# A change to a kernel

A Trainium2 kernel in raw Bass. Each change is traced through the code before it is run; then its result is given, and at the end why.

## The inputs

From the reference program:

~~~python
D_MODEL = 1024
BATCH = 1
SEQ = 512
DEPTH = 2
N_META = 16
ROPE_THETA = 500000.0
EPS = 1e-6
Q_BLOCK = 128
CHUNK = 128
NEG = -1e30
MLA_HEADS = 8
MLA_NOPE = 64
MLA_ROPE = 32
MLA_QK = MLA_NOPE + MLA_ROPE
MLA_V = 64
MLA_Q_RANK = 384
MLA_KV_RANK = 256
SSD_HEADS = 8
SSD_HEAD_DIM = 64
SSD_INNER = SSD_HEADS * SSD_HEAD_DIM
SSD_GROUPS = 2
SSD_STATE = 64
SSD_CONV = 5
SSD_CONV_CH = SSD_INNER + 2 * SSD_GROUPS * SSD_STATE
DIFF_HEADS = 4
DIFF_QK = 64
DIFF_V = 2 * DIFF_QK
DIFF_ROPE = DIFF_QK // 4
MLSTM_HEADS = 4
MLSTM_QK = 64
MLSTM_V = 128
D_MIX = MLA_HEADS * MLA_V + SSD_INNER + DIFF_HEADS * DIFF_V + MLSTM_HEADS * MLSTM_V
D_FF = -(-8 * D_MODEL // (3 * 256)) * 256
IN_COLS = sum(IN_SPLITS)
kernel_name = 'hybrid_mla_ssd_diff_mlstm_encoder'
~~~

The reference program's inputs, by name, type and shape:

~~~text
x: float32 [1, 512, 1024]
meta_tokens: float32 [16, 1024]
attn_norm_g: float32 [2, 1024]
w_in: float32 [2, 1024, 5056]
mla_q_norm_g: float32 [2, 384]
mla_kv_norm_g: float32 [2, 256]
mla_w_uq: float32 [2, 384, 768]
mla_w_ukv: float32 [2, 256, 1024]
mla_q_head_g: float32 [2, 96]
mla_k_head_g: float32 [2, 96]
mla_out_g: float32 [2, 512]
ssd_conv_w: float32 [2, 5, 768]
ssd_conv_b: float32 [2, 768]
ssd_dt_bias: float32 [2, 2, 8]
ssd_a_log: float32 [2, 2, 8]
ssd_d: float32 [2, 8]
ssd_norm_g: float32 [2, 512]
diff_q_head_g: float32 [2, 64]
diff_k_head_g: float32 [2, 64]
diff_lambda: float32 [2, 4, 64]
diff_out_g: float32 [2, 128]
mlstm_i_bias: float32 [2, 2, 4]
mlstm_f_bias: float32 [2, 2, 4]
mlstm_out_g: float32 [2, 128]
w_out: float32 [2, 2048, 1024]
ffn_norm_g: float32 [2, 1024]
w_ffn_in: float32 [2, 1024, 5632]
w_ffn_out: float32 [2, 2816, 1024]
~~~

## The kernel

This version passes the check below. Parts that the changes do not touch are left out, as marked.

~~~python
from contextlib import ExitStack
import numpy as np
import concourse.bass as bass
from concourse import mybir
FP32 = mybir.dt.float32
FP32R = mybir.dt.float32r
BF16 = mybir.dt.bfloat16
ALU = mybir.AluOpType
ACT = mybir.ActivationFunctionType
AX = mybir.AxisListType
DEPTH, D_MODEL, N_META, SEQ = 2, 1024, 16, 512
EPS, NEG = 1e-6, -1e30
P = 128
T = N_META + SEQ
HALF = T // 2
KD = D_MODEL // P
TILES = [(i * P, min(P, T - i * P)) for i in range(-(-T // P))]
NT = len(TILES)
WIDE = NT * P
MLA_H, MLA_NOPE, MLA_ROPE, MLA_V = 8, 64, 32, 64
MLA_QK = MLA_NOPE + MLA_ROPE
MLA_ROWS = MLA_NOPE + 48
Q_RANK, KV_RANK = 384, 256
SSD_H, SSD_P, SSD_G, SSD_N, TAPS = 8, 64, 2, 64, 5
DIFF_H, DIFF_QK, DIFF_V, DIFF_ROPE = 4, 64, 128, 16
ML_H, ML_QK, ML_V = 4, 64, 128
D_FF = 2816
KF = D_FF // P
KM = 16
XS, BM, CM, MISC, ZT, MO, DQ, DK, MQ, MK, MV, CQ, CKV, DV = 0, 4, 5, 6, 7, 11, 15, 19, 23, 25, 27, 31, 34, 36
N_IN = 40
G_TWO, G_SSD, G_ML = 7, 15, 27
TILE_AT = [*range(0, DQ), *range(MQ, CQ), *range(DQ, MQ), *range(CQ, N_IN)]
POS = {t: s for s, t in enumerate(TILE_AT)}
SLOT = KD * P
# ... lines 36 to 38 left out
N_SLOT = S_FOUT + 3 * KD
# ... lines 40 to 46 left out
PIECES = 4
TILE_ORDER = (2, 1, 3, 0, 4)
N_STATE = NT - 1
NDEC = 2 * SSD_H + 2 * ML_H
C_ML, C_DT, C_NM = 2 * SSD_H, NDEC, NDEC + 2 * SSD_H
NCOL = C_NM + 2 * ML_H
NVC = NDEC + NCOL
V_COL, C_COL, M_COL = 0, NDEC, NDEC + C_NM
Q_ROWS, K_SSD, K_ML = 32, 10, 20
# ... lines 56 to 60 left out
    at, out = 0, {}
# ... lines 62 to 68 left out
PARAM, N_PARAM = layout([("attn_g", KD), ("ffn_g", KD), ("q_g", 3), ("kv_g", 2), ("qh_g", 1), ("kh_g", 1), ("mla_out_g", 4),
# ... lines 70 to 77 left out
N_TURN = N_ATT_M + DIFF_U
NORMS = (("z", 0, 4), ("d", 0, 1), ("d", 1, 1), ("d", 2, 1), ("d", 3, 1), ("q", 0, 3), ("d", 4, 1), ("d", 5, 1), ("kv", 0, 2),
# ... lines 80 to 96 stand in the diff
    for slot, what, k in jobs:
        out.setdefault(slot, []).append((what, k))
# ... lines 99 to 108 left out
ML_PLAN = plan([(44, "spread", 0), (45, "spread", 1), (52, "state", 0), (53, "spread", 2), (54, "state", 1), (55, "spread", 3), (56, "state", 2),
                (58, "state", 3)]
               + [(54 + 8 * n + at, what, n) for n in range(NT) for at, what in ((0, "weigh"), (3, "forward"), (6, "backward"))]
               + [(slot, "norm", j) for j, slot in enumerate(NORM_AT)]
               + [(slot - 2, "square", (j, 0)) for j, slot in enumerate(NORM_AT) if NORMS[j][2] == 1]
# ... lines 114 to 119 stand in the diff
TR_X, TR_MV, TR_OM, TR_DV = range(0, 4 * NT, NT)
class Signal:
    def __init__(self, sem, per):
        self.sem, self.per = sem, per
    def at(self, layer, k):
        return layer * self.per + k
def trunk(nc, x_t, w_stream, w_heads, params, consts, out):
    ctx = ExitStack()
    with ctx:
        def sb(name, shape, dtype=FP32):
            return ctx.enter_context(nc.sbuf_tensor(name, shape, dtype))
        def overlaid(name, shape, dtype, at):
            return nc.alloc_sbuf_tensor_at(name, shape, dtype, offset=at)
        def signal(name, per):
            return Signal(ctx.enter_context(nc.semaphore(name)), per)
        h = sb("h", [P, KD, T])
        proj_at = nc.sbuf_base
        proj = sb("proj", [P, N_IN * T])
# ... lines 138 to 144 left out
        w_head = overlaid("w_head", [P, 4, SLOT], FP32, parts_at)
# ... lines 146 to 150 left out
        sq = sb("sq", [P, 2, T])
        rstd = sb("rstd", [P, T])
        rstd2 = sb("rstd2", [P, T])
        ebuf = sb("ebuf", [P, 2, T])
        mbuf = sb("mbuf", [P, 2, WIDE])
        qh = sb("qh", [P, 2, WIDE])
# ... lines 157 to 167 left out
        par = sb("par", [P, DEPTH, N_PARAM])
        sums = sb("sums", [P, 4])
        negmax = sb("negmax", [P, 2])
        rowmax = sb("rowmax", [P, 2])
        rsum = sb("rsum", [P, 2])
        ea = sb("ea", [P, 1])
        lam_p = sb("lam_p", [P, 2, DIFF_QK])
        lam_s = sb("lam_s", [P, 2])
# ... lines 176 to 181 stand in the diff
        hs = sb("hs", [P, 4 * NT])
        pb = ctx.enter_context(nc.psum_tensor("pb", [P, 8, 512], FP32))
        def C(name, rows_=slice(0, P)):
            return con[rows_, CONST[name][0]:CONST[name][1]]
        def par_at(layer, name, i=0, n=1, rows_=slice(0, P)):
            a = PARAM[name][0] + i
            return par[rows_, layer, a:a + n]
        def tile_of(buf, k, a=0, b=T, rows_=slice(0, P)):
            return buf[rows_, k * T + a:k * T + b]
        def halves(ap):
            return ap.rearrange("p (a b) -> p a b", b=HALF)
        def pair(p, rows_=slice(0, P)):
            return pb[rows_, 2 * p:2 * p + 2, 0:HALF]
# ... lines 195 to 237 left out
        MIXED = [ZT + f for f in range(4)] + [MO + f for f in range(4)] + [CQ + f for f in range(4)] + [DV + f for f in range(4)]
# ... lines 239 to 247 left out
        def k_head(hd):
            return (kh[:, 0, :], kh[:, 1, :], tile_of(proj, CM))[hd % 3]
        def q_tiles(layer):
            return TILES if layer < DEPTH - 1 else [(N_META + i * P, P) for i in range(SEQ // P)]
        def n_q(layer):
            return len(q_tiles(layer))
# ... lines 254 to 261 left out
        def query_sums(layer, rows_=slice(0, P)):
# ... lines 263 to 283 left out
        def out_mla(hd):
            own, _ = head_rows(hd)
# ... lines 286 to 288 left out
        def dense_part(layer, u):
            if u < n_q(layer):
                return 0, value_part(u) if layer < DEPTH - 1 else ((0, 2), (2, 4), (4, 6), (6, 8))[u]
            hp, at = (u - 2) // n_q(layer), (u - 2) % n_q(layer)
# ... lines 293 to 297 left out
        def out_part(layer, i):
# ... lines 299 to 316 stand in the diff
                    value(k)
        def prepare(prep, layer, n):
            hd, i = n // n_q(layer), n % n_q(layer)
# ... lines 320 to 326 stand in the diff
                return 2 + (g + 1) % 2
            if G_SSD <= g < G_ML:
# ... lines 329 to 346 left out
        par_in = signal("par_in", 0)
# ... lines 348 to 350 left out
        head_in = [signal(f"head_in{s}", 1) for s in range(4)]
        lead_ready = signal("lead_ready", N_SLOT)
        split = signal("split", N_SLOT)
        mixed_lead = signal("mixed_lead", KM - 1)
        mixed = signal("mixed", KM)
# ... lines 356 to 364 left out
        sq_ready = signal("sq_ready", N_SQ)
        sq_used = signal("sq_used", N_SQ)
        rs_ready = signal("rs_ready", N_RS)
        log_ready = signal("log_ready", N_RS)
        rs_used = signal("rs_used", US_OD + DIFF_H)
# ... lines 370 to 378 left out
        rows_ready = signal("rows_ready", 1)
# ... lines 380 to 415 left out
        c_ps = signal("c_ps", N_STATE)
# ... lines 417 to 424 left out
        nd_scaled = signal("nd_scaled", 2 * NT)
# ... lines 426 to 432 stand in the diff
        osq = signal("osq", NT)
# ... lines 434 to 436 left out
        v_ps = signal("v_ps", NT)
# ... lines 438 to 445 stand in the diff
        r_ready = signal("r_ready", N_ATT_M + DIFF_U)
# ... lines 447 to 460 left out
        pool_chain = signal("pool_chain", 0)
# ... lines 462 to 464 left out
        def _(sp):
            sp.dma_start(raw[:, 0, :], w_stream[0, :, :]).then_inc(loaded[0].sem, 16)
            sp.dma_start(par[:, 0, 0:KD], params[:, 0, 0:KD]).then_inc(gain_in.sem, 16)
            for k in range(KD):
                sp.dma_start(h[:, k, :], x_t[:, k, :]).then_inc(x_in[k].sem, 16)
# ... lines 470 to 475 stand in the diff
                l, s = r // N_RAW, r % N_RAW
                return (v_ps.sem, v_ps.at(l, NT)) if s == N_IN else (split.sem, split.at(l, s + 1 if s < N_IN else s))
# ... lines 478 to 480 left out
            for n in range(DEPTH * N_RAW):
                l, s = n // N_RAW, n % N_RAW
                if n < RAW:
                    continue
                sp.wait_ge(*released(n - RAW))
                sp.dma_start(raw[:, n % RAW, :], w_stream[streamed(n), :, :]).then_inc(loaded[n % RAW].sem, 16)
# ... lines 487 to 493 stand in the diff
            sp.wait_ge(stored.sem, 16 * KD)
        @block.gpsimd
        def _(pool):
            def clear(s):
                for buf in ((), (), (mbuf[:, :, :], cols[:, :, :]), (), (v_tok[:, :],), (qh[:, :, :],), (o_tok[:, :, :], rows2))[s]:
                    nc.gpsimd.memset(buf, 0.0).then_inc(cleared.sem, 1)
            def rest(l, s):
# ... lines 501 to 503 left out
                nc.gpsimd.tensor_tensor(parts[:, n % PARTS, 1, :], w, parts[:, n % PARTS, 0, :].bitcast(FP32),
                                        ALU.subtract).then_inc(split.sem, 1)
            chained = [0]
            def link(ins):
                chained[0] += 1
# ... lines 509 to 516 stand in the diff
                link(nc.gpsimd.tensor_tensor(rstd[first, :], buf[second, :], C("sin_m", second), ALU.mult))
# ... lines 518 to 523 stand in the diff
                src = mixed_source(k)[:, cut]
                nc.gpsimd.tensor_scalar(lead, src, 1.0, None, ALU.mult).then_inc(mixed_lead.sem, 1)
                pool.wait_ge(mixed_lead.sem, mixed_lead.at(l, k + 1))
                nc.gpsimd.tensor_tensor(other, src, lead.bitcast(FP32), ALU.subtract).then_inc(mixed.sem, 1)
            def tables():
                pool.wait_ge(table_in.sem, 16)
                nc.gpsimd.tensor_copy(near[:, 0, :], C("ident"))
                nc.gpsimd.tensor_copy(near[:, 1, :], con[:, mask_at:mask_at + P])
                nc.gpsimd.tensor_copy(near[:, 2, :], con[:, mask_at + 5 * P:mask_at + 6 * P]).then_inc(near_ready.sem, 1)
            def permutations(l):
# ... lines 534 to 538 left out
                for table, own in ((perm_c, C("lin_rs")), (perm_2, lin2[:, :])):
                    to = by_quadrant(table)
# ... lines 541 to 544 left out
                to = perm_v.rearrange("p j (q r) -> p j q r", r=Q_ROWS)
# ... lines 546 to 549 left out
            def ssd_spread(l, k):
# ... lines 551 to 556 left out
                buf = mbuf if k % 2 else ebuf
# ... lines 558 to 614 left out
            def ml_sum(l, n):
# ... lines 616 to 618 left out
                nc.gpsimd.tensor_tensor(o, o, kh[:, 1, 0:4 * (ML_V + 1)].rearrange("p (h v) -> p h v", v=ML_V + 1)[:, :, 0:ML_V],
                                        ALU.add).then_inc(o_ready.sem, 1)
            def cosines(l, j):
                t = NORMS[j][1]
                pool.wait_ge(swapped.sem, swapped.at(l, t + 1))
                nc.gpsimd.tensor_tensor(tile_of(proj, DQ + t), tile_of(proj, DQ + t), C("cos_d"), ALU.mult).then_inc(qcos.sem, 1)
            def ml_job(l, what, n):
                if what == "spread":
                    ml_spread(l, n)
                elif what == "backward":
# ... lines 629 to 634 stand in the diff
                    if l == 0 and s < 7:
                        clear(s)
                    if l == 0 and s == 3:
                        tables()
                    if s == MISC + 2:
                        permutations(l)
                    if MO + 1 <= s < MO + 5:
                        f = s - MO - 1
                        pool.wait_ge(o_tanh.sem, o_tanh.at(l, f + 1))
                        nc.gpsimd.tensor_scalar(tile_of(proj, MO + f), tile_of(proj, MO + f), 0.5, 0.5,
                                                ALU.mult, ALU.add).then_inc(o_sig.sem, 1)
# ... lines 646 to 653 left out
                pool.wait_ge(roped.sem, roped.at(l, 8))
                link(nc.gpsimd.memset(rstd[64:96, :], 0.0))
                link(nc.gpsimd.memset(v_parts[:, NT - 1, :].bitcast(FP32), 0.0))
# ... lines 657 to 675 stand in the diff
                        pool.wait_ge(rs_used.sem, rs_used.at(l, US_OA + 1))
                        for k in range(KD, KD + 4):
                            mixed_split(l, k)
                    if S_OUT1 + 4 <= s < S_OUT2 - 1:
                        f = s - S_OUT1 - 4
                        pool.wait_ge(rs_used.sem, rs_used.at(l, US_OD + f + 1))
                        mixed_split(l, KD + 4 + f)
        @block.tensor
        def _(pe):
            def product(p, lhs_t, rhs, start, stop, rows_=slice(0, P)):
                for a in range(2):
                    last = nc.tensor.matmul(pb[rows_, 2 * p + a, 0:HALF], lhs_t, rhs[:, a * HALF:(a + 1) * HALF],
                                            start=start, stop=stop)
                return last
            def norm_sum(l, s0, n, p, rows_=slice(0, P), ones="ones"):
                for k in range(n):
                    pe.wait_ge(sq_ready.sem, sq_ready.at(l, s0 + k + 1))
                    product(p, C(ones, rows_), sq[rows_, (s0 + k) % 2, :], k == 0, k == n - 1).then_inc(sq_used.sem, 1)
            def added_norm_sum(l, s0, n, p):
                pe.wait_ge(sq_used.sem, sq_used.at(l, s0 + n - 1))
                product(p, C("ones"), sq[:, (s0 + n - 1) % 2, :], True, True).then_inc(sq_used.sem, 1)
            def residual_sum(l, count):
                pe.wait_ge(added.sem, added.at(l, count * KD))
                product(0, C("ones"), rstd2, True, True).then_inc(res_sum.sem, 1)
# ... lines 700 to 935 left out
            def ml_outputs(l, n, d):
# ... lines 937 to 941 left out
                if k is not None:
                    pe.wait_ge(c_ready.sem, c_ready.at(l, k + 1))
                    for hd in range(ML_H):
                        own, c = head_rows(hd)[0], (hd // 2) * (ML_V + 1)
# ... lines 946 to 971 left out
            for l in range(DEPTH):
# ... lines 973 to 1011 left out
                pe.wait_ge(rs_used.sem, rs_used.at(l, 11))
                def v_product(i):
# ... lines 1014 to 1016 left out
                    for c in range(2):
# ... lines 1018 to 1031 stand in the diff
                        pe.wait_ge(head_in[1 + hd // UQ_HEADS].sem, 16 * (l + 1))
                    if stage in (0, 1):
                        w = w_head[:, 1 + hd // UQ_HEADS, :]
                        o = (hd % UQ_HEADS) * 3 * MLA_ROWS
                        for c in ((0,), (1, 2))[stage]:
                            last = product(p, w[:, o + c * MLA_ROWS:o + (c + 1) * MLA_ROWS], tile_of(proj, CQ + c), c == 0, c == 2, rws)
# ... lines 1038 to 1057 stand in the diff
                    pe.wait_ge(p_ready.sem, p_ready.at(l, n_att_m(l) + 2 * u))
                    a, w = q_tiles(l)[i]
                    for b in range(2):
                        for m in range(2):
                            r = slice(64 * m, 64 * m + 64)
                            last = nc.tensor.matmul(pb[0:w, 2 * m + b, 0:HALF], tile_of(proj, DQ + hp, a, a + w, r),
                                                    tile_of(proj, DK + hp, b * HALF, (b + 1) * HALF, r), start=True, stop=True)
                            if b == 1:
                                last.then_inc(s_ps.sem, 1)
# ... lines 1067 to 1080 left out
                def attend(m):
                    pe.wait_ge(pt_rest.sem, pt_rest.at(l, (m + 1) * n_ev(l)))
                    for j in range(NT):
                        lead, rest = tile_of(proj_r, PT_LEAD + j), tile_of(proj_r, PT_REST + j)
                        if m < MLA_H:
                            both = v_parts[:, j, m * P:(m + 1) * P]
# ... lines 1087 to 1094 left out
                def mlstm_turned(i):
                    pe.wait_ge(oscaled.sem, oscaled.at(l, i + 1))
# ... lines 1097 to 1103 stand in the diff
                for n in range(n_att_m(l)):
                    hd, i = n // n_q(l), n % n_q(l)
# ... lines 1106 to 1112 stand in the diff
                    turn(n)
                    prepare(prep, l, n)
                    if hd + 2 >= MLA_H and out_part(l, i):
                        g = hd + 2 - MLA_H
                        pe.wait_ge(mixed.sem, mixed.at(l, KD))
# ... lines 1118 to 1172 left out
        def _(act):
            chained = [0]
            def link(ins):
                chained[0] += 1
                ins.then_inc(act_chain.sem, 1)
                act.wait_ge(act_chain.sem, chained[0])
            def square(l, s, src, rows_=slice(0, P)):
                act.wait_ge(sq_used.sem, sq_used.at(l, max(s - 1, 0)))
                dst = sq[rows_, s % 2, :]
# ... lines 1182 to 1206 left out
            def rsqrt(l, s, p, n, dst, rows_=slice(0, P)):
                root_log(l, s, p, n, dst, rows_)
                root_exp(dst, rows_)
# ... lines 1210 to 1221 left out
            def softmax(l, n):
# ... lines 1223 to 1230 left out
                to = ebuf if n < n_att_m(l) else maps_of(u)
# ... lines 1232 to 1236 left out
            def scaled_second(l, u):
                act.wait_ge(r_ready.sem, r_ready.at(l, n_att_m(l) + u + 1))
                second = maps_of(u)[:, 1, :]
# ... lines 1240 to 1249 left out
            def half_out(l, hd):
                own, across = head_rows(hd)
                act.wait_ge(o_ps.sem, o_ps.at(l, hd + 1))
                nc.scalar.activation(queried(l, out_mla(hd)), query_sums(l, across), ACT.Copy).then_inc(o_half.sem, 1)
# ... lines 1254 to 1256 left out
            def out_dif(l, hp):
                act.wait_ge(o_ps.sem, o_ps.at(l, MLA_H + hp + 1))
                nc.scalar.activation(queried(l, tile_of(proj, DV + hp)), query_sums(l), ACT.Copy).then_inc(o_evac.sem, 1)
                act.wait_ge(o_evac.sem, o_evac.at(l, MLA_H + hp + 1))
                square(l, SQ_O + hp, queried(l, tile_of(proj, DV + hp)))
            def log_dif(l, hp):
                act.wait_ge(rs_used.sem, rs_used.at(l, US_OD + hp))
                root_log(l, SQ_O + hp + 1, 3, DIFF_V, rstd2)
            def lead(l, s):
                l, s = l + s // N_SLOT, s % N_SLOT
                if l == DEPTH:
                    return
                n, r = l * N_SLOT + s, l * N_RAW + s + (s >= N_IN)
                act.wait_ge(loaded[r % RAW].sem, 16 * (r // RAW + 1))
# ... lines 1271 to 1277 stand in the diff
                act.wait_ge(tr_ready.sem, tr_ready.at(l, TR_X + i + 1))
# ... lines 1279 to 1281 left out
                nc.scalar.activation(x_tok[0:w, i, :], pb[0:w, turn_bank(TR_X + i), 0:512], ACT.Copy).then_inc(tr_evac.sem, 1)
            def b_token_major(l):
# ... lines 1284 to 1286 left out
                nc.scalar.activation(b_tok[0:w, NT - 1, :], pb[0:w, 3, 0:P], ACT.Copy).then_inc(b_ready.sem, 1)
# ... lines 1288 to 1356 left out
            def norm(l, j):
                what, _, n = NORMS[j]
                act.wait_ge(rs_used.sem, rs_used.at(l, j))
                rsqrt(l, SQ_OF[j] + n, 2, {"z": 512, "d": DIFF_QK, "q": Q_RANK, "kv": KV_RANK}[what], rstd2)
            def ml_job(l, what, n):
# ... lines 1362 to 1370 left out
                elif what == "out":
# ... lines 1372 to 1377 stand in the diff
            lead(0, 0)
            act.wait_ge(gain_in.sem, 16)
            act.wait_ge(eps_ready.sem, 1)
            for l in range(DEPTH):
# ... lines 1382 to 1434 left out
                for p in range(PIECES * (N_IN - G_SSD)):
                    if p % PIECES == 0 and G_SSD + p // PIECES + 1 < N_IN:
                        lead(l, G_SSD + p // PIECES + 1)
                    for what, n in SSD_PLAN.get(p, ()):
                        ssd_job(l, what, n)
# ... lines 1440 to 1456 stand in the diff
                    act.wait_ge(tails_zero.sem, tails_zero.at(l, 1))
                    dst = v_parts[0:w, i, :].rearrange("p (h b v) -> p h b v", h=MLA_H, b=2)[:, :, 0, :]
                    nc.scalar.activation(dst, pb[0:w, VALUE_BANK[i], 0:512].rearrange("p (h v) -> p h v", h=MLA_H),
# ... lines 1460 to 1466 stand in the diff
                    hd, i = n // n_q(l), n % n_q(l)
# ... lines 1468 to 1491 left out
                for i in range(NT):
                    w = TILES[i][1]
                    act.wait_ge(tr_ready.sem, tr_ready.at(l, TR_DV + i + 1))
                    dst = v_parts[0:w, i, :].rearrange("p (h b v) -> p h b v", h=DIFF_H, b=2)[:, :, 0, :]
# ... lines 1496 to 1537 left out
                    lead(l, S_FIN + 2 * j + 3)
                if l + 1 < DEPTH:
# ... lines 1540 to 1546 stand in the diff
                    lead(l, s)
                    k = s - S_FOUT - 4
                    if k >= 0 and k % 3 == 0 and l + 1 < DEPTH:
# ... lines 1550 to 1552 left out
        def _(dve):
            chained = [0]
            def link(ins):
                chained[0] += 1
                ins.then_inc(dve_chain.sem, 1)
                dve.wait_ge(dve_chain.sem, chained[0])
# ... lines 1559 to 1577 left out
            def mixed_split(l, k):
                cut = slice(N_META if l == DEPTH - 1 else 0, T)
                lead, rest = (ap[:, cut] for ap in mixed_parts(k))
                src = tile_of(proj, MIXED[k])[:, cut]
                link(nc.vector.tensor_copy(lead, src))
                nc.vector.tensor_tensor(rest, src, lead.bitcast(FP32), ALU.subtract).then_inc(mixed.sem, 1)
# ... lines 1584 to 1599 left out
            def conv(l, f):
                mid = TAPS // 2
                acc, src = tap_sums(f), tile_of(proj, f)
# ... lines 1603 to 1613 left out
            def normed(l, src, gain, rows_=slice(0, P), count=True):
                ins = nc.vector.scalar_tensor_tensor(out=src, in0=src, scalar=gain, in1=rstd2[rows_, :], op0=ALU.mult, op1=ALU.mult)
                return ins.then_inc(rs_used.sem, 1) if count else ins
# ... lines 1617 to 1834 left out
            def norm(l, j):
                what, t, n = NORMS[j]
                tile = {"z": ZT, "d": DQ, "q": CQ, "kv": CKV}[what] + t
                gain = {"z": "ssd_g", "d": "dq_g" if t < 4 else "dk_g", "q": "q_g", "kv": "kv_g"}[what]
# ... lines 1839 to 1845 left out
            def turned(l, j):
# ... lines 1847 to 1879 left out
            for l in range(DEPTH):
# ... lines 1881 to 1883 left out
                        add_square(l, 0, KD - 1)
# ... lines 1885 to 1891 stand in the diff
                    scale_out(l, g, tile_of(proj, g))
# ... lines 1893 to 1895 left out
                    if g == MISC:
                        dve.wait_ge(table_in.sem, 16)
                        dve.wait_ge(evac.sem, evac.at(l, MISC + 1))
                        nc.vector.tensor_scalar(ebuf[d24, 0, :], tile_of(proj, MISC, rows_=d24), par_at(l, "bias", rows_=d24),
                                                C("sign", d24), ALU.add, ALU.mult).then_inc(dec_u.sem, 1)
# ... lines 1901 to 1907 left out
                    if g == MISC + 2:
# ... lines 1909 to 1912 left out
                        dec, sp, ig = kh[d24, 0, :], mbuf[d24, 1, 0:T], rows2[d24, :]
# ... lines 1914 to 1950 left out
                def value_rest(i):
                    w = TILES[i][1]
                    dve.wait_ge(v_lead.sem, v_lead.at(l, VALUES.index(i) + 1))
# ... lines 1954 to 1975 stand in the diff
                                                              op0=ALU.mult, op1=ALU.mult)
# ... lines 1977 to 1983 stand in the diff
                for n in range(n_att_m(l)):
                    hd, i = n // n_q(l), n % n_q(l)
# ... lines 1986 to 2067 left out
    cq, ckv, kr, z = 0, 384, 640, 672
# ... lines 2069 to 2093 left out
        for hd in range(MLA_H):
# ... lines 2095 to 2109 left out
    def put(name, v, rows_=P):
# ... lines 2111 to 2169 left out
    sel, rs, ig, sp = (np.zeros((P, n), f) for n in (NDEC, NCOL, NCOL, NCOL))
# ... lines 2171 to 2203 left out
~~~

## The check

Each version is built for the chip and then run in the instruction-level simulator with its race detector on. The run must end, and the outputs must be finite and agree with the reference within bounds. A version can fail by a data race, a semaphore race, a deadlock, NaN or inf, wrong values, a read of memory that it has not written, or a refusal by the build. The simulator fills memory that was never written with NaN and refuses most reads of bytes that still belong to an earlier tile.

## Change 1, to the kernel above

~~~diff
--- before.py
+++ after.py
@@ -80,17 +80,19 @@
          ("d", 6, 1), ("d", 7, 1))
 SQ_OF = [sum(n for _, _, n in NORMS[:j]) for j in range(len(NORMS))]
 SQ_M = sum(n for _, _, n in NORMS)
-SQ_A = SQ_M + 2 * MLA_H
+N_PREP = MLA_H + MLA_H // 2
+SQ_A = SQ_M + N_PREP
 SQ_O = SQ_A + 4
 N_SQ = SQ_O + DIFF_H
 RS_A, RS_N, RS_M = 0, 1, 12
-RS_OA = RS_M + 2 * MLA_H
+RS_OA = RS_M + N_PREP
 RS_OD = RS_OA + 1
 RS_F = RS_OD + DIFF_H
 N_RS = RS_F + 1
-US_OA = 11 + 2 * MLA_H
+US_OA = 11 + N_PREP
 US_OD = US_OA + 1
-PREPS = [(0, 0), (0, 1), (1, 0), (1, 1)] + [(hd, side) for hd in range(2, MLA_H) for side in (1, 0)]
+PREPS = [(0, 0), (0, 1), (1, 0)] + [e for m in range(1, MLA_H // 2) for e in ((m, 1), (2 * m, 0), (2 * m + 1, 0))]
+KK, RSTD_K, ROPE_SUM = MQ, MQ + 1, MK
 PT_LEAD, PT_REST = 0, 26
 def plan(jobs):
     out = {}
@@ -114,6 +116,7 @@
                + [(slot, "square", (j, c)) for j, c, slot in ((0, 0, 53), (0, 1, 53), (0, 2, 54), (0, 3, 55), (5, 0, 75), (5, 1, 75), (5, 2, 76),
                                                               (8, 0, 85), (8, 1, 85))]
                + [(slot, "add", (j, c)) for j, c, slot in ((0, 1, 54), (0, 2, 55), (0, 3, 57), (5, 1, 75), (5, 2, 77), (8, 1, 86))]
+               + [(57, "rope_square", 0)] + [(61 + n, "rope", n) for n in range(5)]
                + [(slot, "out", n) for n, slot in enumerate(OUT_AT)]
                + [(95, "root", 0), (96, "scale", 0), (96, "scale", 1), (97, "scale", 2), (97, "scale", 3), (98, "root", 1), (99, "scale", 4)]
                + [(slot, "turned", j) for j, slot in TURNED_AT] + [(slot + 1, "roped", j) for j, slot in TURNED_AT])
@@ -176,6 +179,7 @@
         lam_e = sb("lam_e", [P, 2])
         neg_lam = sb("neg_lam", [P, 1])
         gain_d = sb("gain_d", [P, 1])
+        gain_k = sb("gain_k", [P, DEPTH, 2])
         eps = sb("eps", [P, 1])
         den = sb("den", [P, NT])
         den2 = sb("den2", [P, NT])
@@ -299,18 +303,20 @@
             if layer == DEPTH - 1:
                 return (None, (0, 3), (3, 6), (6, 8))[i]
             return (None, (0, 2), (2, 4), (4, 6), (6, 8))[i]
-        OPENING = (("p", 0, 0), ("p", 1, 0), ("t", 0, 0), ("p", 3, 0), ("t", 1, 0), ("p", 2, 0), ("v", 3, 0), ("t", 2, 0), ("p", 4, 0),
-                   ("p", 0, 1), ("p", 1, 1), ("t", 3, 0), ("t", 4, 0), ("v", 4, 0), ("p", 2, 1), ("p", 3, 1), ("v", 0, 0), ("v", 1, 0),
-                   ("p", 4, 1), ("v", 2, 0))
+        OPENING = (("r", 0, 0), ("p", 0, 0), ("p", 1, 0), ("t", 0, 0), ("p", 3, 0), ("t", 1, 0), ("p", 2, 0), ("v", 3, 0), ("t", 2, 0),
+                   ("p", 4, 0), ("p", 0, 1), ("p", 1, 1), ("t", 3, 0), ("t", 4, 0), ("v", 4, 0), ("p", 2, 1), ("v", 0, 0), ("v", 1, 0),
+                   ("v", 2, 0))
         VALUES = [k for what, k, _ in OPENING if what == "v"]
         VALUE_BANK = {3: 4, 4: 4, 0: 5, 1: 4, 2: 5}
         OUT_BANK = (4, 5, 5, 4, 5)
-        def prep_pair(hd, side):
-            return ((0, 1), (3, 1))[hd][side] if hd < 2 else 3
-        def opening(value, turned_out, prep):
-            for what, k, hd in OPENING:
+        def prep_pair(n, side):
+            return side if n == 0 else 3
+        def opening(value, turned_out, prep, rope_sum):
+            for what, k, n in OPENING:
                 if what == "p":
-                    prep(k, hd)
+                    prep(k, n)
+                elif what == "r":
+                    rope_sum()
                 elif what == "t":
                     turned_out(k)
                 else:
@@ -320,7 +326,10 @@
             if hd + 2 < MLA_H:
                 stages = ((), (3,), (4,), (0, 1), (2,)) if layer < DEPTH - 1 else ((3,), (4,), (0, 1), (2,))
                 for stage in stages[i]:
-                    prep(stage, hd + 2)
+                    if stage < 3:
+                        prep(stage, hd + 2)
+                    elif hd % 2 == 0:
+                        prep(stage, hd // 2 + 1)
         TURN, TAIL = 4, 5
         def bank_pair(g):
             if G_TWO <= g < G_SSD:
@@ -426,7 +435,7 @@
         o_ready = signal("o_ready", NT)
         swapped = signal("swapped", 8)
         signed = signal("signed", 0)
-        roped = signal("roped", 8 + 2 * MLA_H)
+        roped = signal("roped", 8 + N_PREP)
         qcos = signal("qcos", 8)
         tr_ready = signal("tr_ready", 4 * NT)
         tr_evac = signal("tr_evac", 4 * NT)
@@ -438,8 +447,14 @@
         v_lead = signal("v_lead", 2 * NT)
         v_ready = signal("v_ready", NT)
         tails_zero = signal("tails_zero", 1)
-        p_ps = signal("p_ps", 2 * MLA_H)
-        p_copy = signal("p_copy", 2 * MLA_H)
+        p_ps = signal("p_ps", N_PREP)
+        p_copy = signal("p_copy", N_PREP)
+        k_added = signal("k_added", MLA_H // 2)
+        rope_squared = signal("rope_squared", 1)
+        rope_turned = signal("rope_turned", 1)
+        rope_ps = signal("rope_ps", 1)
+        rope_summed = signal("rope_summed", 1)
+        rope_low = signal("rope_low", 1)
         s_ps = signal("s_ps", N_ATT)
         max_ready = signal("max_ready", N_ATT)
         p_ready = signal("p_ready", N_ATT)
@@ -470,6 +485,9 @@
             sp.dma_start(raw[:, 1, :], w_stream[1, :, :]).then_inc(loaded[1].sem, 16)
             sp.dma_start(par[:, 0, KD:N_PARAM], params[:, 0, KD:N_PARAM]).then_inc(par_in.sem, 16)
             sp.dma_start(par[:, 1:DEPTH, :], params[:, 1:DEPTH, :]).then_inc(par_in.sem, 16)
+            for l in range(DEPTH):
+                a = PARAM["kh_g"][0]
+                sp.dma_start(gain_k[MLA_NOPE:2 * MLA_NOPE, l, :], params[0:MLA_NOPE, l, a:a + 2]).then_inc(par_in.sem, 16)
             sp.dma_start(con[:, 0:2 * P], consts[:, 0:2 * P]).then_inc(const_in.sem, 16)
             sp.dma_start(con[:, 2 * P:N_CONST], consts[:, 2 * P:N_CONST]).then_inc(table_in.sem, 16)
             def released(r):
@@ -487,7 +505,14 @@
                 if s == N_IN:
                     for c in (1, 0, 2, 3):
                         sp.wait_ge(w_used.sem, w_used.at(l, N_IN - 1 if c < 2 else N_IN))
-                        sp.dma_start(w_head[:, c, :], w_heads[4 * l + c, :, :]).then_inc(head_in[c].sem, 16)
+                        if c:
+                            sp.dma_start(w_head[:, c, :], w_heads[4 * l + c, :, :]).then_inc(head_in[c].sem, 16)
+                            continue
+                        to = w_head[:, 0, :].rearrange("p (m b a n) -> p m a b n", b=2, a=2, n=MLA_NOPE)
+                        src = w_heads[4 * l, :, :].rearrange("p (m a b n) -> p m a b n", a=2, b=2, n=MLA_NOPE)
+                        for a in range(2):
+                            for b in range(2):
+                                sp.dma_start(to[:, :, a, b, :], src[:, :, a, b, :]).then_inc(head_in[0].sem, 16)
             for k in range(KD):
                 sp.wait_ge(evac.sem, evac.at(DEPTH - 1, G_FOUT + k + 1))
                 sp.dma_start(out[:, k, :], h[:, k, N_META:T]).then_inc(stored.sem, 16)
@@ -509,8 +534,8 @@
                 ins.then_inc(pool_chain.sem, 1)
                 pool.wait_ge(pool_chain.sem, chained[0])
             def rotate(l, e):
-                hd, side = PREPS[e]
-                buf, half = k_head(hd) if side else qh[:, hd % 2, 0:T], MLA_ROPE // 2
+                hd, half = PREPS[e][0], MLA_ROPE // 2
+                buf = qh[:, hd % 2, 0:T]
                 first, second, both = slice(64, 64 + half), slice(96, 96 + half), slice(MLA_NOPE, MLA_ROWS)
                 pool.wait_ge(rs_used.sem, rs_used.at(l, 11 + e + 1))
                 link(nc.gpsimd.tensor_tensor(rstd[second, :], buf[first, :], C("sin_m", first), ALU.mult))
@@ -518,6 +543,38 @@
                 link(nc.gpsimd.tensor_tensor(buf[both, :], buf[both, :], C("cos_m", both), ALU.mult))
                 nc.gpsimd.tensor_tensor(buf[both, :], buf[both, :], rstd[both, :], ALU.add).then_inc(roped.sem, 1)
                 pool.wait_ge(roped.sem, roped.at(l, 8 + e + 1))
+            def key_square(l, e):
+                s = SQ_M + e
+                pool.wait_ge(rope_summed.sem, rope_summed.at(l, 1))
+                pool.wait_ge(sq_ready.sem, sq_ready.at(l, s + 1))
+                nc.gpsimd.tensor_tensor(sq[:, s % 2, :], sq[:, s % 2, :], tile_of(proj, ROPE_SUM), ALU.add).then_inc(k_added.sem, 1)
+                pool.wait_ge(k_added.sem, k_added.at(l, PREPS[e][0] + 1))
+            def key_rows(l, e):
+                m, low, both = PREPS[e][0], slice(0, 48), slice(MLA_NOPE, MLA_ROWS)
+                pool.wait_ge(rs_ready.sem, rs_ready.at(l, RS_M + e + 1))
+                pool.wait_ge(rope_low.sem, rope_low.at(l, 1))
+                pool.wait_ge(s_ps.sem, s_ps.at(l, max(2 * m - 1, 0) * n_q(l)))
+                link(nc.gpsimd.tensor_tensor(k_head(2 * m)[both, :], tile_of(proj, MISC, rows_=low), tile_of(proj, RSTD_K, rows_=low), ALU.mult))
+                nc.gpsimd.tensor_tensor(k_head(2 * m + 1)[both, :], tile_of(proj, MISC, rows_=both), tile_of(proj, RSTD_K, rows_=both),
+                                        ALU.mult).then_inc(roped.sem, 1)
+                pool.wait_ge(roped.sem, roped.at(l, 8 + e + 1))
+            def rope_turn(l, n):
+                half = MLA_ROPE // 2
+                first, second, both = slice(64, 64 + half), slice(96, 96 + half), slice(MLA_NOPE, MLA_ROWS)
+                own, turned = proj[:, MISC * T:(MISC + 1) * T], qh[:, 0, 0:T]
+                if n == 0:
+                    pool.wait_ge(rope_squared.sem, rope_squared.at(l, 1))
+                    pool.wait_ge(c_ps.sem, c_ps.at(l, N_STATE))
+                    link(nc.gpsimd.memset(turned[64:96, :], 0.0))
+                    link(nc.gpsimd.tensor_scalar(own[both, :], own[both, :], par_at(l, "kh_g", rows_=both), None, ALU.mult))
+                elif n == 1:
+                    link(nc.gpsimd.tensor_tensor(turned[second, :], own[first, :], C("sin_m", first), ALU.mult))
+                elif n == 2:
+                    link(nc.gpsimd.tensor_tensor(turned[first, :], own[second, :], C("sin_m", second), ALU.mult))
+                elif n == 3:
+                    link(nc.gpsimd.tensor_tensor(own[both, :], own[both, :], C("cos_m", both), ALU.mult))
+                else:
+                    nc.gpsimd.tensor_tensor(own[both, :], own[both, :], turned[both, :], ALU.add).then_inc(rope_turned.sem, 1)
             def mixed_split(l, k):
                 cut = slice(N_META if k >= KD and l == DEPTH - 1 else 0, T)
                 lead, other = (ap[:, cut] for ap in mixed_parts(k))
@@ -629,6 +686,8 @@
                     ml_sum(l, n)
                 elif what == "turned":
                     cosines(l, n)
+                elif what == "rope":
+                    rope_turn(l, n)
             for l in range(DEPTH):
                 for s in range(G_SSD + 1):
                     rest(l, s)
@@ -657,19 +716,23 @@
                 link(nc.gpsimd.memset(tile_of(proj_r, PT_LEAD + NT - 1).bitcast(FP32), 0.0))
                 nc.gpsimd.memset(tile_of(proj_r, PT_REST + NT - 1).bitcast(FP32), 0.0).then_inc(tails_zero.sem, 1)
                 pool.wait_ge(tails_zero.sem, tails_zero.at(l, 1))
-                for e in range(2 * MLA_H):
-                    if e == 2 * MLA_H - 1:
+                for e, (n, side) in enumerate(PREPS):
+                    if side:
+                        key_square(l, e)
+                        key_rows(l, e)
+                        continue
+                    if n == MLA_H - 1:
                         rest(l, S_OUT1)
                         pool.wait_ge(split.sem, split.at(l, S_OUT1 + 1))
                     rotate(l, e)
-                    if e == 1:
+                    if n == 2:
                         pool.wait_ge(w_used.sem, w_used.at(l, N_IN))
                         pool.wait_ge(rs_used.sem, rs_used.at(l, RS_N))
                         pool.wait_ge(tr_evac.sem, tr_evac.at(l, TR_OM + NT))
-                    if e % 2 and 1 <= e // 2 <= KD // 2:
-                        mixed_split(l, e - 3)
-                        mixed_split(l, e - 2)
-                        pool.wait_ge(mixed.sem, mixed.at(l, e - 1))
+                    if n in (2, 4):
+                        for k in range(2 * n - 4, 2 * n):
+                            mixed_split(l, k)
+                        pool.wait_ge(mixed.sem, mixed.at(l, 2 * n))
                 for s in range(S_OUT1 + 1, N_SLOT):
                     rest(l, s)
                     if s == S_OUT1 + 3:
@@ -1018,14 +1081,20 @@
                         last = nc.tensor.matmul(pb[0:wd, VALUE_BANK[i], 0:512], tile_of(proj, CKV + c, a, a + wd),
                                                 w_uv[:, c * 512:(c + 1) * 512], start=(c == 0), stop=(c == 1))
                     last.then_inc(v_ps.sem, 1)
-                def prep(stage, hd):
+                def rope_sum():
+                    pe.wait_ge(rope_squared.sem, rope_squared.at(l, 1))
+                    product(1, C("ones", slice(0, 48)), tile_of(proj, MISC, rows_=slice(0, 48)), True, True).then_inc(rope_ps.sem, 1)
+                def prep(stage, n):
                     side = stage // 3
-                    e = PREPS.index((hd, side))
-                    rws = slice(0, MLA_ROWS)
-                    p = prep_pair(hd, side)
+                    e = PREPS.index((n, side))
+                    hd = 2 * n if side else n
+                    rws = slice(0, P if side else MLA_ROWS)
+                    p = prep_pair(n, side)
                     if stage in (0, 3):
-                        pe.wait_ge(log_ready.sem, log_ready.at(l, RS_M + (e if e > 3 else 2 if e == 3 else 0)))
+                        pe.wait_ge(log_ready.sem, log_ready.at(l, RS_M + (e if e > 2 else 0)))
                         pe.wait_ge(o_evac.sem, o_evac.at(l, max(hd - 2, 0)))
+                        if e == 1:
+                            pe.wait_ge(rope_summed.sem, rope_summed.at(l, 1))
                         if e == 2:
                             pe.wait_ge(evac.sem, evac.at(l, N_IN))
                     if stage == 0:
@@ -1038,20 +1107,24 @@
                         if stage == 1:
                             last.then_inc(p_ps.sem, 1)
                     elif stage == 3:
-                        pe.wait_ge(head_in[0].sem, 16 * (l + 1))
+                        pe.wait_ge(head_in[0].sem, 64 * (l + 1))
                         for c in range(2):
-                            o = (2 * hd + c) * MLA_NOPE
-                            last = product(p, w_head[:, 0, o:o + MLA_NOPE], tile_of(proj, CKV + c), c == 0, c == 1, slice(0, MLA_NOPE))
+                            o = (2 * n + c) * P
+                            last = product(p, w_head[:, 0, o:o + P], tile_of(proj, CKV + c), c == 0, c == 1)
                         last.then_inc(p_ps.sem, 1)
                     else:
                         pe.wait_ge(p_copy.sem, p_copy.at(l, e + 1))
-                        norm_sum(l, SQ_M + e, 1, p, rws)
+                        if side:
+                            pe.wait_ge(k_added.sem, k_added.at(l, n + 1))
+                        norm_sum(l, SQ_M + e, 1, p, rws, "ones_h" if side else "ones")
                 def scores(n):
                     hd, i = n // n_q(l), n % n_q(l)
                     a = q_tiles(l)[i][0]
                     pe.wait_ge(p_ready.sem, p_ready.at(l, max(n - 1, 0)))
                     if i == 0:
-                        pe.wait_ge(roped.sem, roped.at(l, 8 + 2 * hd + 2))
+                        e = max(PREPS.index((hd, 0)), PREPS.index((hd // 2, 1)))
+                        pe.wait_ge(roped.sem, roped.at(l, 8 + e + 1))
+                        pe.wait_ge(rs_used.sem, rs_used.at(l, 11 + e + 1))
                     product(n % 2, qh[0:MLA_ROWS, hd % 2, a:a + P], k_head(hd)[0:MLA_ROWS, :], True, True).then_inc(s_ps.sem, 1)
                 def score_pair(u):
                     hp, i = u // n_q(l), u % n_q(l)
@@ -1097,7 +1170,7 @@
                     pe.wait_ge(tr_evac.sem, tr_evac.at(l, TR_OM + max(0, i if i == 2 else i - 1)))
                     pe.wait_ge(v_ready.sem, v_ready.at(l, 1 if i == 3 else 0))
                     out_transposes(l, TR_OM + i, to_features(o_ml), i)
-                opening(v_product, mlstm_turned, prep)
+                opening(v_product, mlstm_turned, prep, rope_sum)
                 pe.wait_ge(v_ready.sem, v_ready.at(l, NT))
                 scores(0)
                 scores(1)
@@ -1106,7 +1179,7 @@
                     if n + 2 < n_att_m(l):
                         scores(n + 2)
                     if i == 0 and hd >= 1:
-                        pe.wait_ge(log_ready.sem, log_ready.at(l, RS_M + min(2 * (hd + 2), 2 * MLA_H)))
+                        pe.wait_ge(log_ready.sem, log_ready.at(l, RS_M + min(hd + 2, MLA_H) + min((hd + 1) // 2 + 1, MLA_H // 2)))
                         if hd == MLA_H - 1:
                             pe.wait_ge(evac.sem, evac.at(l, G_OUT1 + 1))
                         attend(hd - 1)
@@ -1271,7 +1344,7 @@
                 if n >= PARTS:
                     act.wait_ge(w_used.sem, n - PARTS + 1)
                 if s == N_IN:
-                    act.wait_ge(p_ps.sem, p_ps.at(l, 2 * MLA_H))
+                    act.wait_ge(p_ps.sem, p_ps.at(l, N_PREP))
                 nc.scalar.activation(parts[:, n % PARTS, 0, :], raw[:, r % RAW, :], ACT.Copy).then_inc(lead_ready.sem, 1)
             def first_token_major(l, i):
                 w = TILES[i][1]
@@ -1372,6 +1445,10 @@
                     ml_out_square(l, n)
                 elif what == "root":
                     ml_out_root(l, n)
+                elif what == "rope_square":
+                    act.wait_ge(rows_ready.sem, rows_ready.at(l, 1))
+                    nc.scalar.activation(tile_of(proj, MISC, rows_=slice(0, 48)), tile_of(proj, MISC, rows_=slice(MLA_NOPE, MLA_ROWS)),
+                                         ACT.Square).then_inc(rope_squared.sem, 1)
                 elif what == "norm":
                     norm(l, n)
             nc.scalar.preload_act_table_set("natural_log_exp_and_others")
@@ -1440,17 +1517,27 @@
                     for what, n in ML_PLAN.get(p, ()):
                         ml_job(l, what, n)
                 rws = slice(0, MLA_ROWS)
-                def prep(stage, hd):
+                def prep(stage, n):
                     side = stage // 3
-                    e = PREPS.index((hd, side))
+                    e = PREPS.index((n, side))
                     if stage in (1, 3):
                         act.wait_ge(p_copy.sem, p_copy.at(l, e + 1))
                         act.wait_ge(sq_used.sem, sq_used.at(l, SQ_M + e - 1))
-                        nc.scalar.activation(sq[rws, (SQ_M + e) % 2, :], k_head(hd)[rws, :] if side else qh[rws, hd % 2, 0:T],
-                                             ACT.Square).then_inc(sq_ready.sem, 1)
+                        if side:
+                            nc.scalar.activation(sq[:, (SQ_M + e) % 2, :], tile_of(proj, KK), ACT.Square).then_inc(sq_ready.sem, 1)
+                        else:
+                            nc.scalar.activation(sq[rws, (SQ_M + e) % 2, :], qh[rws, n % 2, 0:T], ACT.Square).then_inc(sq_ready.sem, 1)
                     elif stage in (2, 4):
                         act.wait_ge(rs_used.sem, rs_used.at(l, 11 + e))
-                        rsqrt(l, SQ_M + e + 1, prep_pair(hd, side), MLA_QK, rstd2, rws)
+                        if stage == 2:
+                            rsqrt(l, SQ_M + e + 1, prep_pair(n, side), MLA_QK, rstd2, rws)
+                        else:
+                            if n:
+                                act.wait_ge(roped.sem, roped.at(l, 8 + PREPS.index((n - 1, 1)) + 1))
+                            rsqrt(l, SQ_M + e + 1, prep_pair(n, side), MLA_QK, tile_of(proj, RSTD_K))
+                def rope_sum():
+                    act.wait_ge(rope_ps.sem, rope_ps.at(l, 1))
+                    nc.scalar.activation(halves(tile_of(proj, ROPE_SUM)), pair(1), ACT.Copy, scale=1.0 / MLA_NOPE).then_inc(rope_summed.sem, 1)
                 def value_lead(i):
                     w = TILES[i][1]
                     act.wait_ge(v_ps.sem, v_ps.at(l, VALUES.index(i) + 1))
@@ -1460,7 +1547,7 @@
                                          ACT.Copy).then_inc(v_lead.sem, 1)
                 def nothing(i):
                     return None
-                opening(value_lead, nothing, prep)
+                opening(value_lead, nothing, prep, rope_sum)
                 softmax(l, 0)
                 scaled_map(l, 0)
                 for n in range(n_att_m(l)):
@@ -1540,7 +1627,7 @@
                     nc.scalar.preload_act_table_set("natural_log_exp_and_others")
                 for s in range(S_FOUT + 2, N_SLOT + 2):
                     if s == N_SLOT + 1 and l + 1 < DEPTH:
-                        act.wait_ge(par_in.sem, 32)
+                        act.wait_ge(par_in.sem, 64)
                         act.wait_ge(w_used.sem, w_used.at(l, N_SLOT - 1))
                         for k in range(KD):
                             gain_lead(l + 1, k)
@@ -1885,7 +1972,7 @@
                 if l == 0:
                     for k in range(KD):
                         add_square(l, 0, k)
-                dve.wait_ge(par_in.sem, 32)
+                dve.wait_ge(par_in.sem, 64)
                 dve.wait_ge(rs_ready.sem, rs_ready.at(l, RS_A + 1))
                 d24 = slice(0, NDEC)
                 for g in range(G_SSD):
@@ -1954,22 +2041,36 @@
                     parts_of = v_parts[0:w, i, :].rearrange("p (h b v) -> p h b v", h=MLA_H, b=2)
                     nc.vector.tensor_tensor(parts_of[:, :, 1, :], pb[0:w, VALUE_BANK[i], 0:512].rearrange("p (h v) -> p h v", h=MLA_H),
                                             parts_of[:, :, 0, :].bitcast(FP32), ALU.subtract).then_inc(v_ready.sem, 1)
-                rws, kr = slice(0, MLA_ROWS), slice(MLA_NOPE, MLA_ROWS)
-                def prep(stage, hd):
+                rws, nope = slice(0, MLA_ROWS), slice(0, MLA_NOPE)
+                def prep(stage, n):
                     side = stage // 3
-                    e = PREPS.index((hd, side))
-                    buf = k_head(hd) if side else qh[:, hd % 2, 0:T]
-                    if stage in (1, 3):
-                        dve.wait_ge(s_ps.sem, s_ps.at(l, max(hd - 1 - side, 0) * n_q(l)))
+                    e = PREPS.index((n, side))
+                    if stage == 1:
+                        dve.wait_ge(s_ps.sem, s_ps.at(l, max(n - 1, 0) * n_q(l)))
+                        dve.wait_ge(rope_turned.sem, rope_turned.at(l, 1))
                         dve.wait_ge(p_ps.sem, p_ps.at(l, e + 1))
-                        if side == 1:
-                            nc.vector.tensor_copy(buf[kr, :], tile_of(proj, MISC, rows_=kr))
-                        m = slice(0, MLA_ROWS if side == 0 else MLA_NOPE)
-                        nc.vector.tensor_copy(halves(buf[m, :]), pair(prep_pair(hd, side), m)).then_inc(p_copy.sem, 1)
+                        nc.vector.tensor_copy(halves(qh[rws, n % 2, 0:T]), pair(prep_pair(n, side), rws)).then_inc(p_copy.sem, 1)
                         dve.wait_ge(p_copy.sem, p_copy.at(l, e + 1))
-                    elif stage in (2, 4):
+                    elif stage == 3:
+                        dve.wait_ge(p_ps.sem, p_ps.at(l, e + 1))
+                        nc.vector.tensor_copy(halves(tile_of(proj, KK)), pair(prep_pair(n, side))).then_inc(p_copy.sem, 1)
+                        dve.wait_ge(p_copy.sem, p_copy.at(l, e + 1))
+                    elif stage == 2:
                         dve.wait_ge(rs_ready.sem, rs_ready.at(l, RS_M + e + 1))
-                        normed(l, buf[rws, :], par_at(l, ("qh_g", "kh_g")[side], rows_=rws), rws)
+                        normed(l, qh[rws, n % 2, 0:T], par_at(l, "qh_g", rows_=rws), rws)
+                    elif stage == 4:
+                        dve.wait_ge(s_ps.sem, s_ps.at(l, max(2 * n - 1, 0) * n_q(l)))
+                        dve.wait_ge(rs_ready.sem, rs_ready.at(l, RS_M + e + 1))
+                        high = slice(MLA_NOPE, 2 * MLA_NOPE)
+                        for rows_, gain, dst in ((nope, par_at(l, "kh_g", rows_=nope), k_head(2 * n)),
+                                                 (high, gain_k[high, l, 0:1], k_head(2 * n + 1))):
+                            last = nc.vector.scalar_tensor_tensor(out=dst[nope, :], in0=tile_of(proj, KK, rows_=rows_), scalar=gain,
+                                                                  in1=tile_of(proj, RSTD_K, rows_=rows_), op0=ALU.mult, op1=ALU.mult)
+                        last.then_inc(rs_used.sem, 1)
+                def rope_sum():
+                    dve.wait_ge(rope_ps.sem, rope_ps.at(l, 1))
+                    dve.wait_ge(rope_turned.sem, rope_turned.at(l, 1))
+                    nc.vector.tensor_copy(tile_of(proj, MISC, rows_=slice(0, 48)), tile_of(proj, MISC, rows_=slice(MLA_NOPE, MLA_ROWS))).then_inc(rope_low.sem, 1)
                 def mlstm_turned(i):
                     def gate(dst, src):
                         return nc.vector.scalar_tensor_tensor(out=dst, in0=src, scalar=par_at(l, "ml_out_g"), in1=dst,
@@ -1977,7 +2078,7 @@
                     if i == 0:
                         dve.wait_ge(o_sig.sem, o_sig.at(l, 4))
                     from_transposes(l, TR_OM + i, feature_block(proj, MO, i), i, True, gate)
-                opening(value_rest, mlstm_turned, prep)
+                opening(value_rest, mlstm_turned, prep, rope_sum)
                 row_max(l, 0)
                 row_max(l, 1)
                 inverse_sum(l, 0)
~~~

### Trace

1. Hunks in order.
- Constants: N_PREP = 12; PREPS becomes (0,0),(0,1),(1,0),(1,1),(2,0),(3,0),(2,1),(4,0),(5,0),(3,1),(6,0),(7,0). Proj tiles KK=23, RSTD_K=24, ROPE_SUM=25.
- ML_PLAN gains rope_square at slot 57 and rope 0..4 at slots 61..65.
- `gain_k` [128,2,2] is added.
- OPENING, `prep_pair`, `opening`, `prepare`: keys are handled per head pair; a new "r" job.
- Signals: per-layer counts become N_PREP; six new semaphores.
- SP: two more DMAs on `par_in`; `w_head[:,0]` arrives in four DMAs on `head_in[0]`.
- Pool: `rotate` is for queries only; `key_square`, `key_rows`, `rope_turn`; new prep loop.
- PE: `rope_sum` into pair 1; new prep, scores and attend waits.
- ACT: rope_square, KK square, rsqrt into RSTD_K, ROPE_SUM; `par_in` 64.
- DVE: `par_in` 64; copy into KK; key scaling; copy of MISC rows 64:112 to 0:48.

2. Counts. `par_in` gets 2+2 DMAs = 64, matching both printed waits; any other waits on it are left out. `head_in[0]` gets 64 per layer against `64 * (l + 1)`. `p_ps`, `p_copy` and `roped` (beyond the first 8) get one increment per e, 12 each. `rs_used` gets 8 from `normed` and 4 from stage 4, again 12. The totals agree.

3. Prep order. Opening: q0 (e0), k0 (e1), q1 (e2). `prepare`, hd=0: stages 3,4 give `prep(stage, 1)` = e3, then q2 = e4. hd=1: q3 = e5. hd=2: k2 = e6, q4 = e7. hd=3: e8. hd=4: e9, e10. hd=5: e11. This is the PREPS order. The attend wait at hd=1 is 3+2=5 logs (e0..e4); at hd=2, 4+2=6; at hd=7, 8+4=12. Each counts only preps issued before that point.

4. Weights. The source column is m·256+a·128+b·64, with a the head in the pair and b the contraction chunk (old `o = (2 * hd + c) * 64`). The destination is m·256+b·128+a·64, and the PE reads `o = (2 * n + c) * P`: two heads side by side for chunk c. The layouts fit.

5. Values. ROPE_SUM is the sum of squares of the raw rope rows, divided by 64. `key_square` adds it to all 128 rows, and "ones_h" sums 64 rows per half if it is block-diagonal (the definition is left out), giving nope² plus rope². Rotation is linear per column, so applying rstd afterwards is equivalent. `gain_k[64:128, l, 0]` holds `kh_g` rows 0:64. The arithmetic holds.

6. MISC rows 0:48. ACT writes squares after `rows_ready`, whose increment is left out. The PE reads them after `rope_squared`. The DVE overwrites them after `rope_ps` and `rope_turned`. Pool reads after `rope_low`. Rows 64:112 are read by the Square and first modified by `rope_turn` n=0 behind `pool.wait_ge(rope_squared...)`. Every printed pair is chained.

7. Pair 1 in the opening. `rope_sum` is the first PE job and waits only on `rope_squared`. Earlier readers of banks 2,3 are covered, if at all, by `pe.wait_ge(rs_used..., 11)` and left-out lines. In the old code the first writer was e1's stage 3, directly after q0's stage 0, behind `log_ready >= RS_M` and `o_evac`. That log wait is now skipped for `rope_sum`; the eleventh `rs_used` follows the eleventh norm's root, which is the same log count RS_M=12 (RS_N=1 plus 11). The k0 product waits `rope_summed`, so ACT's read has finished.

8. e2 now writes pair 3 and waits `log_ready >= RS_M + 0`, `evac >= N_IN`, the old e2 rule for pair 3. For e>2 the wait RS_M+e covers the log of e−1. For e3 this is e2's log. Closed.

9. Scores into pairs 0 and 1: scores(0) waits `roped` and `rs_used` for e=1, which follow both logs. Those banks are free.

10. Tiles 23, 24, 25 are mLSTM q and k tiles. KK is written by the DVE after all its ML jobs. Their PE readers precede `p_ps` in PE order, and the Trainium skill, "TensorE: Matmul & The Clock Gate", states that matmuls complete in program order. ROPE_SUM is written after `rope_ps`, likewise. Other readers are left out.

11. KK reuse, e3 after e1: is ACT's Square of KK (e1) complete before the DVE copy? The copy waits `p_ps >= 4`; that product waited `log_ready >= RS_M+3`, after norm_sum e1, after `sq_ready`. The DVE's own stage-4 reads of KK end with `rs_used` for e1; `normed` e2 lies between, and scores(0) waited on that `rs_used` before the e3 product. Ordered.

12. RSTD_K reuse: ACT waits `rs_used >= 11+e` and `roped` of the previous pair. Both readers are covered.

13. `sq` slot: `key_square` waits `sq_ready`, the PE waits `k_added`, and the next writer of the slot waits `sq_used >= SQ_M+e-1`, the norm_sum two back. Sound.

14. k_head buffers. Pair m=1 writes heads 2,3: CM tile and kh[0], which scores of head 0 read; waits are `s_ps >= 1·n_q`. Pair 2 writes kh[1] (head 1) and CM (head 2), waiting 3·n_q. Pair 3 waits 5·n_q. Is it a deadlock? With n_q=5, e3 stage 4 is at n=2, and scores(4) is issued at n=2 before `prepare`; s_ps=5 needs p_ready ≥ 3, softmax(2), which needs row_max(2) from the DVE. Its place is left out. With n_q=4, stage 4 is at n=1 and scores(3) is issued at n=1. It likely resolves.

15. Semaphore `rs_used` at stage 4: two DVE instructions, the increment on the last. Both read KK/RSTD_K; only the last signals, on one in-order datapath. Their SBUF inputs share a start partition (0/0, 64/64/64), which the Trainium skill, "VectorE: DVE Perf Modes", requires. The high half writes to partitions 0:64 from 64:128, a quadrant-aligned shift.

16. rstd2: q at e waits `rs_used >= 11+e`, unchanged logic.

17. Pool order: `key_square` and `key_rows` for e3 come after rotate e2. `key_rows` needs stage 4 of ACT, which needs only `k_added`, already given. `key_rows` m=0 writes kh[0], kh[1] rows 64:112 with `s_ps >= 0`; `ml_sum` reads kh[:,1] earlier on Pool, with several self-waits (`link`, `tails_zero`) between. The DVE stage 4 write to kh[1] rows 0:64 follows `rs_ready` e1, which follows `k_added`, which follows those Pool waits. The first tensor_tensor has inputs at 0:48 and output at 64:112, like the shifts in `rotate`.

18. `rope_turn` borrows qh[:,0] rows 64:112 during the mLSTM phase, after `c_ps >= N_STATE`. Whether other mLSTM jobs use qh[:,0] later is left out. The DVE q0 copy waits `rope_turned`. For layer 1, head 6 scores finished long before. `pool` reads `kh_g` from `par` transitively after the DVE's `par_in` wait. `mixed_split` k=0..3 at n=2, 4..7 at n=4, with waits 4 and 8, covers KD=8.

19. Weighing. No printed pair is unordered, counts agree and the algebra matches. The riskiest printed access is the overwrite of kh[0] while head 0 scores run, closed by `wait_ge(s_ps..., max(2 * m - 1, 0) * n_q(l))` on both Pool and DVE. Remaining risk lies in left-out users of qh[:,0], MISC rows 0:48 and banks 2,3. The version is expected to pass.

Verdict before the run: it passes the check (chance of passing: 62 in 100).

### Result

The version failed with a data race.

~~~text
RaceCondition: Serialization hazard (Pool instruction with Q7 core 4 writing SBUF partitions 64-79 then Pool instruction with Q7 core 0 writing SBUF partitions 64-79): the earlier instruction is Pool instruction #102 and engine Pool is only synchronized with Pool instructions through #99 when the current instruction issues; two Q7 cores both reading, or both writing, the same 16 SBUF partitions at the same time can corrupt data and hang the Pool engine (seen on trn2 hardware). Make the Pool engine wait for the earlier instruction's completion before it issues the current one.
Earlier instruction:
I-786 :  PL TensorTensor wait:S[nd_scaled]>=2 out=[dt.float32@o_tok_set+1024:[[2560, 128], [1, 512]]] in=[dt.float32@o_tok_set+1024:[[2560, 128], [1, 512]], dt.float32@kh_set+528:[[1056, 128], [129, 4], [1, 128]]] op=AluOpType.add  update:S[o_ready]++1
Current instruction:
I-789 :  PL Memset wait:S[c_ps]>=4 out=[dt.float32@qh_set+81920:[[1280, 32], [1, 528]]] mode=Const constant=0  update:S[pool_chain]++1
~~~

## Trying a fix

The message pairs Pool instruction #102, I-786, with I-789. I-786 is the add in `ml_sum`: it covers 128 partitions from 0, so core 4 writes 64-79, and it signals `o_ready`. I-789 is `memset(turned[64:96, :], 0.0)` in `rope_turn`, where cores count from partition 64, so core 0 writes 64-79. Its `c_ps` wait leaves Pool synchronized only through #99. `ML_PLAN` places backward 0 at slot 60 and the change's rope 0 at slot 61, without a Pool wait between them. The repair must complete full-height Pool work before each shifted step, and shifted work before the next full-height one. The last rope add lacks such a wait before `ml_sum` at slot 68. `cosines` and `rest` also leave their full-height instructions unawaited; the left-out loops likely interleave them with slots 61 to 65. Waiting at these producers avoids guessing their slots.

~~~diff
--- before.py
+++ after.py
@@ -529,4 +529,5 @@
                 nc.gpsimd.tensor_tensor(parts[:, n % PARTS, 1, :], w, parts[:, n % PARTS, 0, :].bitcast(FP32),
                                         ALU.subtract).then_inc(split.sem, 1)
+                pool.wait_ge(split.sem, split.at(l, s + 1))
             chained = [0]
             def link(ins):
@@ -566,4 +567,5 @@
                     pool.wait_ge(rope_squared.sem, rope_squared.at(l, 1))
                     pool.wait_ge(c_ps.sem, c_ps.at(l, N_STATE))
+                    pool.wait_ge(o_ready.sem, o_ready.at(l, 1))
                     link(nc.gpsimd.memset(turned[64:96, :], 0.0))
                     link(nc.gpsimd.tensor_scalar(own[both, :], own[both, :], par_at(l, "kh_g", rows_=both), None, ALU.mult))
@@ -576,4 +578,5 @@
                 else:
                     nc.gpsimd.tensor_tensor(own[both, :], own[both, :], turned[both, :], ALU.add).then_inc(rope_turned.sem, 1)
+                    pool.wait_ge(rope_turned.sem, rope_turned.at(l, 1))
             def mixed_split(l, k):
                 cut = slice(N_META if k >= KD and l == DEPTH - 1 else 0, T)
@@ -680,4 +683,5 @@
                 pool.wait_ge(swapped.sem, swapped.at(l, t + 1))
                 nc.gpsimd.tensor_tensor(tile_of(proj, DQ + t), tile_of(proj, DQ + t), C("cos_d"), ALU.mult).then_inc(qcos.sem, 1)
+                pool.wait_ge(qcos.sem, qcos.at(l, t + 1))
             def ml_job(l, what, n):
                 if what == "spread":
~~~

The first `ml_sum` gives `o_ready` count 1 in each layer before rope 0, so the new wait closes the reported pair. The other three waits each follow their own increment and cannot deadlock if the counts advance in order, as `swapped.at(l, t + 1)` and the existing `split` wait for `S_OUT1` indicate. The risks are left-out Pool jobs in these slots, and a fault in `qh[:, 0]`, MISC or the PSUM pairs that the early stop hid. Chance of passing: 66 in 100.

The patched version passed the check.

The run confirms that the patched waits satisfy the check, not that each is needed; the patched version was not run on a chip. The patch cures the fault but over-orders: every `rest` now waits for its own completion, giving up overlap between Pool's cores even far from the rope steps. The first try says "without a Pool wait between them"; `rope_squared` and `c_ps` are waited on there, but neither names the add's semaphore. The interleaving of `cosines` and `rest` was guessed from left-out lines, and no hunk was tested alone.

## Why change 1 failed

The deciding rule comes from the message: two Q7 cores must not both read, or both write, the same 16 partitions at once. The Trainium skill, "GPSIMD Engine Reference", agrees that consecutive Pool instructions are no barrier between cores.

Before the change, no rope job stood at slot 61 behind the unwaited add of slot 60.

The message reports corruption and hangs on trn2 (this kernel was not run on a chip).

The trace in hindsight. Step 18 went wrong: "`rope_turn` borrows qh[:,0] rows 64:112 during the mLSTM phase, after `c_ps >= N_STATE`." It asked only who else touches those bytes and never looked at the Pool neighbours of the memset.

The diff held a hint: `rotate` is entered after Pool waits on its own `tails_zero`, `roped`, `split` or `mixed` counts, and `rope_turn` had no such wait on entry. `link` waits after an instruction, not before it, so it could not protect the first memset. Step 17 looked at Pool's own waits for `key_rows`, but the same look was not given to `rope_turn`.

Step 19, "No printed pair is unordered", is false. Two details that did not decide the run are false too. Step 7 puts the old e1 stage 3 "directly after q0's stage 0", but the old `OPENING` has `("p", 1, 0)` and `("t", 0, 0)` between them. Step 17 says that stage 4 of ACT "needs only `k_added`", but ACT also waits on `rs_used` there and, for `n` above 0, on `roped`. The counts of steps 2 and 3 recount correctly. The trace named no second fault.

To carry over. When a GpSimd instruction with an operand that starts at a partition other than its neighbours' operands, such as 64:96 among 128-partition jobs, is inserted, list its neighbours in the Pool stream. Where a different core would read in both instructions, or write in both, the same 16 partitions, check that Pool waits for the earlier one to complete before it issues the later one, even where the buffers differ.
